# A change to a kernel

A Trainium2 kernel in raw Bass for eight cores. Each change is traced through the code before it is run; then its result is given, and at the end why.

## The inputs

From the reference program:

~~~python
D_MODEL = 2048
BATCH = 8
SEQ = 2048
DEPTH = 4
CHUNK = 64
QBLK = 128
EPS = 1e-6
A_HEADS = 8
A_NOPE = 128
A_ROPE = 64
A_VDIM = 128
A_QLORA = 512
A_KVLORA = 256
ROPE_THETA = 10000.0
B_HEADS = 8
B_HDIM = 128
B_PREV = 8
B_BAND = (B_PREV + 1) * CHUNK
REL_CLIP = 128
SG_WIDTH = D_MODEL
SG_GROUPS = 8
SG_LEN = 128
A_WIDTH = A_HEADS * A_VDIM
B_WIDTH = B_HEADS * B_HDIM
AB_WIDTH = A_WIDTH + B_WIDTH
AB_IN = A_QLORA + A_KVLORA + A_ROPE + 3 * B_WIDTH + AB_WIDTH
N_EVEN = (DEPTH + 1) // 2
N_ODD = DEPTH // 2
kernel_name = "hybrid_mla_bandattn_gmlp_sandwich_adaln"
def setup_inputs(seed: int = 0) -> dict:
    key = jax.random.key(seed)
    ks = jax.random.split(key, 20)
    f32 = jnp.float32
    nrm = lambda k, shp, s: jax.random.normal(k, shp, f32) * s
    return {
        "x": nrm(ks[0], (BATCH, SEQ, D_MODEL), 1.0),
        "c": nrm(ks[1], (BATCH, D_MODEL), 1.0),
        "w_mod": nrm(ks[2], (DEPTH, D_MODEL, 3 * D_MODEL), 0.5 * D_MODEL ** -0.5),
        "b_mod": nrm(ks[3], (DEPTH, 3 * D_MODEL), 0.01),
        "g_pre": 1.0 + nrm(ks[4], (DEPTH, D_MODEL), 0.05),
        "g_post": 1.0 + nrm(ks[5], (DEPTH, D_MODEL), 0.05),
        "ab_w_in": nrm(ks[6], (N_EVEN, D_MODEL, AB_IN), D_MODEL ** -0.5),
        "a_g_q": 1.0 + nrm(ks[7], (N_EVEN, A_QLORA), 0.05),
        "a_w_uq": nrm(ks[8], (N_EVEN, A_QLORA, A_HEADS * (A_NOPE + A_ROPE)), A_QLORA ** -0.5),
        "a_g_kv": 1.0 + nrm(ks[9], (N_EVEN, A_KVLORA), 0.05),
        "a_w_ukv": nrm(ks[10], (N_EVEN, A_KVLORA, A_HEADS * (A_NOPE + A_VDIM)), A_KVLORA ** -0.5),
        "b_rel_bias": nrm(ks[11], (N_EVEN, B_HEADS, 2 * REL_CLIP + 1), 0.5),
        "ab_w_out": nrm(ks[12], (N_EVEN, AB_WIDTH, D_MODEL), AB_WIDTH ** -0.5),
        "sg_w_in": nrm(ks[13], (N_ODD, D_MODEL, 3 * SG_WIDTH), D_MODEL ** -0.5),
        "sg_ln_g": 1.0 + nrm(ks[14], (N_ODD, SG_WIDTH), 0.05),
        "sg_ln_b": nrm(ks[15], (N_ODD, SG_WIDTH), 0.01),
        "sg_w_s": nrm(ks[16], (N_ODD, SG_GROUPS, SG_LEN, SG_LEN), 0.5 * SG_LEN ** -0.5),
        "sg_b_s": 1.0 + nrm(ks[17], (N_ODD, SG_GROUPS, SG_LEN), 0.05),
        "sg_w_out": nrm(ks[18], (N_ODD, SG_WIDTH, D_MODEL), SG_WIDTH ** -0.5),
    }
~~~

## The kernel

This version passes the check below. Parts that the changes do not touch are left out, as marked.

~~~python
import numpy as np
from contextlib import ExitStack
import concourse.bass as bass
import concourse.mybir as mybir
from concourse.bass_utils import run_bass_kernel_spmd
F32 = mybir.dt.float32
BF16 = mybir.dt.bfloat16
AF = mybir.ActivationFunctionType
ALU = mybir.AluOpType
S = 2048
D = 2048
DEPTH = 4
EPS = 1e-6
NEG = -30000.0
T16 = range(16)
NRING = 16
class Marks:
    def __init__(self):
        self.places = {}
        self.counting = True
    def put(self, key, name, value):
        if not self.counting:
            assert self.places[key] == (name, value), key
        else:
            assert key not in self.places, key
            self.places[key] = (name, value)
    def at(self, *key):
        if self.counting:
            return ("pe", 0)
        return self.places[key]
class Blank:
    def matmul(self, *a, **k):
        return self
# ... lines 34 to 37 left out
    def __init__(self, e, name, sems, marks):
        self.e = e
        self.name = name
        self.sems = sems
        self.marks = marks
        self.n = 0
        self.passed = {}
        self.dmas = 0
        self.landed = [0] * NRING
    def wait_ge(self, name, value):
        if value > self.passed.get(name, 0):
            self.passed[name] = value
            self.e.wait_ge(self.sems[name], value)
    def own(self):
        self.wait_ge(self.name, self.n)
    def done(self, ins, *key):
        ins.then_inc(self.sems[self.name], 1)
        self.n += 1
        if key:
            self.marks.put(key, self.name, self.n)
    def dma(self, o, i, *key, transpose=False):
        slot = self.dmas % NRING
        self.dmas += 1
        name = "%s_dma%d" % (self.name, slot)
        self.wait_ge(name, self.landed[slot])
        self.landed[slot] += 16
        if transpose:
            self.e.dma_start_transpose(out=o, in_=i).then_inc(self.sems[name], 16)
        else:
            self.e.dma_start(out=o, in_=i).then_inc(self.sems[name], 16)
        self.marks.put(key, name, self.landed[slot])
class Banks:
    def __init__(self):
        self.emptied = [None] * 8
        self.turn = 0
    def take(self, b, *event):
        before = self.emptied[b]
        self.emptied[b] = event
        return before
    def next(self):
        b = self.turn % 8
        self.turn += 1
        return b
VS = 130
QB, KB, VB, TBB, PTB, STG, TANH = 0, 8, 16, 26, 30, 38, 41
CKV2 = 26
ROPE_C = [3, 5, 7, 9]
LA = 3
# ... lines 86 to 101 left out
def make_jobs():
    jobs = []
    for n in range(16):
        for g in range(4):
            tl = head_tiles(n, g)
            ends = [max(k for k, e in enumerate(tl) if e[1] < 128 * j + 128 and e[2] > 128 * j) for j in range(4)]
            for idx, one in enumerate(tl):
                jobs.append((n, g, idx, [j for j in range(4) if ends[j] == idx], one))
    return jobs
MOD_BEFORE = {(0, 0): (0, 1), (0, 2): (0, 0), (1, 1): (0, 2), (1, 2): (1, 1), (1, 0): (1, 2), (2, 1): (1, 0),
              (2, 0): (2, 1), (2, 2): (2, 0), (3, 1): (2, 2), (3, 2): (3, 1), (3, 0): (3, 2)}
JOBS = make_jobs()
PV_END = len(JOBS) - 1
def in_y(n):
    return n >= 8 and (n - 8) % 4 < 2
class Plan:
    def __init__(self):
        self.steps = []
        self.banks = Banks()
        self.stat = 0
        self.mixy = {}
        self.modend = None
        self.build()
    def add(self, *step):
        self.steps.append(step)
    def st(self):
        self.stat += 1
        return 8 * ((self.stat - 1) % 8)
# ... lines 130 to 175 left out
        def scale(t):
            if t not in scaled:
                scaled.add(t)
                self.add("h0scale", t, self.st())
# ... lines 180 to 191 left out
    def modmm(self, m, buf, grow, b):
        before = self.banks.take(b, "modsum", *m)
        self.add("modmm", *m, buf, grow, b, before)
        if m[2] == 7 and grow == 42:
            self.modend = m
    def modfin(self):
        if self.modend:
            self.add("modfin", *self.modend, 42)
            self.modend = None
    def cq(self, l, t, hr, yr, late):
        b = self.banks.next()
        before = self.banks.take(b, "cq_n", l, t)
        self.add("cq", l, t, hr, yr, b, before, self.st(), late)
    def ckv_pass(self, l, hr, yr, behind):
        self.add("ckvset", l, yr)
        for t in range(16):
            b = self.banks.next()
            before = self.banks.take(b, "ckv_n", l, t)
            self.add("ckv", l, t, hr, yr, b, before, self.st())
            b = self.banks.next()
            before = self.banks.take(b, "qr_m2", l, t)
            self.add("qr", l, t, yr, b, before)
            behind(t)
    def even(self, l, hr, mods):
        yr = 1 - hr
        banks = self.banks
        n_a = len(mods) - 8
        state = {"busy": None, "load": 0, "mm": 0, "cur": -1}
        line = []
        def falloc():
            if not line:
                return banks.next()
            b = next(b for b in line if b != state["busy"])
            line.remove(b)
            line.append(b)
            return b
        def group(kind, n, x, count, cost):
            one = {"kind": kind, "n": n, "x": x, "count": count}
            return [(one, k, cost) for k in range(count)]
        def run(item):
            one, k, _ = item
            if one["kind"] == "load":
                if one["x"] < 4:
                    self.add("woutload", l, one["x"], hr)
                else:
                    self.add("wvload", l + 1, 0, hr)
                return
            if k == 0:
                one["b"] = falloc()
                state["busy"] = one["b"]
                one["before"] = banks.take(one["b"], "evac", l, one["kind"], one["n"], one["x"])
            self.add("fill", l, one, k, hr, yr)
            if k == one["count"] - 1:
                self.add("evac", l, one, yr)
                state["busy"] = None
                if line:
                    line.remove(one["b"])
                    line.append(one["b"])
        def gate(n, tg):
            return group("gate", n, tg, 64, 0.26)
        def qk(n, kind, tg):
            return group(kind, n, tg, 16 if n >= 8 else 4 if kind == "q" else 2, 1.0)
        def va(n, tg):
            return group("va", n, tg, 8, 0.26)
        def vb(p, t2):
            return group("vb", p, t2, 32, 0.51)
        def qkv_a(n):
            return [qk(n, "q", tg) for tg in range(4)] + [qk(n, "k", tg) for tg in range(4)] + [va(n, tg) for tg in range(4)]
        def fills(n):
# ... lines 261 to 284 left out
                    out += f
            if n == 13:
                for tg in range(4):
                    out += gate(14, tg)
                return out + [({"kind": "load", "x": 0}, 0, 0.0)]
            return out + gate(n + 1, 0)
        def mbuf(k):
            return ("W", 0, 8 * (k % 2)) if k < n_a else ("G", yr, 12)
        def m_load():
            k = state["load"]
            state["load"] += 1
            if k < 2:
                after = ("qrT", l, 15)
            elif k < n_a:
                after = ("modmm", *mods[k - 2])
            elif k == n_a:
                after = ("fill", l, "q", 7, 3)
            else:
                after = ("modmm", *mods[k - 1])
            self.add("modload", *mods[k], mbuf(k), after)
        def m_mm():
            k = state["mm"]
            state["mm"] += 1
            assert k >= n_a or state["cur"] < 6
            self.modmm(mods[k], mbuf(k), 30, falloc())
# ... lines 310 to 326 left out
        def behind(t):
            now = []
            if t in (7, 11):
                now = qk(0, "q", t // 4 - 1)
            elif t in (9, 13):
                now = qk(0, "k", t // 4 - 2) + va(0, t // 4 - 2)
            for f in now:
                run(f)
        self.add("ldw", l, 0, yr)
        self.add("ldg", l, 0)
        self.add("ldw", l, 1, yr)
        self.ckv_pass(l, hr, yr, behind)
        for k in range(2):
            m_load()
        self.add("ones", l, 0, yr)
        self.add("ones", l, 1, yr)
        for f in gate(0, 0) + qk(0, "q", 2) + qk(0, "q", 3) + gate(0, 1) + qk(0, "k", 2) + va(0, 2) + gate(0, 2) + qk(0, "k", 3) + va(0, 3) + gate(0, 3):
            run(f)
        line += [0, 1, 2, 6, 7]
        fl = []
        tot = em = 0.0
        hj = 0
        nj = len(JOBS)
        n_head = [40] * 8 + [28] * 8
        pc = {"n": 0, "s": 0}
        ob = {}
        left = {(n, g, j) for n in range(16) for g in range(4) for j in range(4)}
        pvs = []
        for x in range(nj):
            if True:
                n = JOBS[x][0]
                if n != state["cur"]:
                    while fl:
                        run(fl.pop(0))
                    state["cur"] = n
                    hj = 0
# ... lines 363 to 438 left out
        self.banks.turn = 0
    def odd(self, l, hr, mods, final):
        yr = 1 - hr
        banks = self.banks
# ... lines 443 to 445 left out
        def tmp(*event):
            k = tmps["n"] % 3
            tmps["n"] += 1
            before = tmp_free[k]
            tmp_free[k] = event
            return k, before
        def vtile(cg, t):
            b = banks.next()
            before = banks.take(b, "v_stat", l, cg, t)
            k, free = tmp("v_row", l, cg, t)
            self.add("vtile", l, cg, t, hr, b, before, k, free, self.st() if cg == 3 else 0)
        def vload(t):
            self.add("vload", l, t)
        def vnorm(t):
            self.add("vnorm", l, t)
        def mix(t):
            for q in range(4):
                b = banks.next()
                before = banks.take(b, "mix", l, t, q)
                fcs = range(4 * q, 4 * q + 4)
                late = [fc for fc in fcs if (fc, t // 4) in ug]
                k = free = None
                if late:
                    k, free = tmp("mixy", l, t, q)
                    self.mixy[(l, t, q)] = True
                self.add("mix", l, t, q, yr, b, before, late, k, free)
            sv.add(t)
        def unit(fc, tg):
            bg = banks.next()
            bu = banks.next()
            bg_before = banks.take(bg, "silu", l, fc, tg)
            bu_before = banks.take(bu, "unit", l, fc, tg)
            k, free = tmp("unit", l, fc, tg)
            nd = sum(1 for t in range(4 * tg, 4 * tg + 4) if t in sv)
            self.add("unit", l, fc, tg, hr, yr, bg, bg_before, bu, bu_before, k, free, nd)
            ug.add((fc, tg))
        def next_weights(p):
            if p + 1 < 4:
                self.add("wvload", l, p + 1, yr)
            elif p + 1 < 12:
                self.add("pairload", l, p + 1 - 4)
        def m_load(p):
            k = state["load"]
            state["load"] += 1
            a = (16 * ((p + 1) % 2) if p else 0) + 8 * (state["pl"] % 2)
            state["pl"] += 1
            state["buf"].append(a)
            if p == 0:
                after = ("hT", l, 15) if state["pl"] < 3 else ("modmm", *mods[k - 2])
            elif p == 1:
                after = ("modmm", *mods[k - 2])
            elif p < 5:
                after = ("vtile", l, p - 1, 15)
            else:
                after = ("unit_u", l, 2 * (p - 5) + 1, 3)
            self.add("modload", *mods[k], ("W", 0, a), after)
        def m_mm():
            k = state["mm"]
            state["mm"] += 1
            self.modmm(mods[k], ("W", 0, state["buf"].pop(0)), 42, banks.next())
        state = {"load": 0, "mm": 0, "mix": 0, "pl": 0, "buf": []}
        per = [2, 4, 2, 2, 2, 2, 2, 2, 2, 2, 2, 0] if mods else [0] * 12
        def mm_steps(p):
            if p < 2:
                return ((13, 15), (4, 5, 9, 10))[p]
            return (5, 7) if p < 4 else (2, 3)
        def one_mix():
            if state["mix"] < 16:
                t = state["mix"]
                if t + 1 < 16:
                    vnorm(t + 1)
                mix(t)
                if t + 2 < 16:
                    vload(t + 2)
                state["mix"] += 1
# ... lines 521 to 571 left out
def build():
    nc = bass.Bass("TRN2", target_bir_lowering=False)
    def din(name, shape, dt=F32):
        return nc.dram_tensor(name, list(shape), dt, kind="ExternalInput").ap()
    def dscr(name, shape, dt):
        return nc.dram_tensor(name, list(shape), dt).ap()
    x_in = din("x", [S, D])
    ccol = din("ccol", [128, 16])
    w_mod = din("w_mod", [4, D, 6144])
    b_mod = din("b_mod", [4, 6144])
    g_pre = din("g_pre", [4, D])
    g_post = din("g_post", [4, D])
    ab_w_in = din("ab_w_in", [2, D, 5952])
    a_g_q = din("a_g_q", [2, 512])
    a_w_uq = din("a_w_uq", [2, 512, 1536])
    a_g_kv = din("a_g_kv", [2, 256])
    a_w_ukv = din("a_w_ukv", [2, 256, 2048])
    tb43 = din("tb43", [2, 8, 128, 384])
    crep = din("crep", [128, 16])
    ab_w_out = din("ab_w_out", [2, D, D])
    sg_w_in = din("sg_w_in", [2, D, 6144])
    lng_col = din("lng_col", [128, 32])
    lnb_col = din("lnb_col", [128, 32])
    sg_w_s = din("sg_w_s", [2, 8, 128, 128])
    sg_b_s = din("sg_b_s", [2, 1024])
    sg_w_out = din("sg_w_out", [2, D, D])
    ropec = din("ropec", [128, 1024])
    ropes = din("ropes", [128, 1024])
    out = nc.dram_tensor("out", [S, D], F32, kind="ExternalOutput").ap()
    XS = [dscr("XA", [S, D], F32), dscr("XB", [S, D], F32)]
    X_OUT = [XS[1], XS[0], XS[1], out]
    X_IN = [x_in, XS[1], XS[0], XS[1]]
    MODROW = dscr("MODROW", [4, 3, D], F32)
    VR = dscr("VR", [S, D], F32)
    es = ExitStack()
    with es:
        def sb(name, shape, dt):
            return es.enter_context(nc.sbuf_tensor(name, list(shape), dt))
        RG = [sb("RG0", [128, 32768], BF16), sb("RG1", [128, 32768 + 64], BF16)]
        G = [RG[r][:, 0:32768].rearrange("p (k t) -> p k t", t=2048) for r in range(2)]
        W = sb("W", [128, 16384], BF16)
        R = sb("R", [128, 11 * 2048], BF16)
        PS = es.enter_context(nc.psum_tensor("PS", [128, 4096], F32))
        csrep = sb("csrep", [128, 16], BF16)
        acc = sb("acc", [128, 512], F32)
        mrow = sb("mrow", [128, 192], BF16)
        mone = sb("mone", [128, 64], BF16)
        st = sb("st", [128, 64], F32)
        st2 = sb("st2", [128, 32], F32)
        crep_t = sb("crep_t", [128, 16], F32)
        ccol_t = sb("ccol_t", [128, 16], F32)
        sems = {n: es.enter_context(nc.semaphore(n + "_done")) for n in ("pe", "act", "dve", "pool")}
        for n in ("sp", "pool"):
            for k in range(NRING):
                sems["%s_dma%d" % (n, k)] = es.enter_context(nc.semaphore("%s_dma%d" % (n, k)))
        marks = Marks()
        at = marks.at
        plan = Plan()
        steps = plan.steps
        def Rb(a, n):
            return R[:, a * 512:(a + n) * 512]
        def Rf(a, n):
            return Rb(a, n).bitcast(F32)
        def Wb(a, n):
            return W[:, a * 512:(a + n) * 512]
        def Wf(a, n):
            return Wb(a, n).bitcast(F32)
        def bank(b):
            return PS[:, b * 512:(b + 1) * 512]
        def tile(t):
            return slice(t * 128, (t + 1) * 128)
        def tgs(tg):
            return slice(tg * 512, (tg + 1) * 512)
        def strip_rows(v):
            return v.rearrange("(j c) -> j c", c=512).unsqueeze(1).to_broadcast([4, 32, 512])
        def rep_row(v):
            return v.unsqueeze(0).to_broadcast([128, v.shape[0]])
        def kcols(v, c):
            return v.rearrange("p (k c) -> p k c", c=c)
        def krows(src):
            return src.rearrange("(k p) c -> p k c", p=128)
        def mod_view(buf):
            kind, a, k = buf
            return Wb(k, 8) if kind == "W" else RG[a][:, k * 2048:(k + 2) * 2048]
        def x0_view(t):
            k = (6, 7, 0, 1)[t] if t < 4 else 2 + t % 4
            return RG[1][:, k * 4096:(k + 1) * 4096].bitcast(F32)
        def ht0_view(t):
            return (Rb(24, 4), Wb(16, 4), Wb(20, 4))[t % 3]
        def x_view(l, t):
            return (Rf(24, 8), Rf(32, 8), Wf(16 if l % 2 else 0, 8))[(t + 2) % 3]
        def ht_view(l, t):
            return (Rb(40, 4), Wb(24 if l % 2 else 8, 4))[t % 2]
        def cq_stage(t, yr):
            k = t % 6
            return G[yr][:, 1 + k // 3, (k % 3) * 512:(k % 3 + 1) * 512]
        def v_view(n, yr):
            x = n % 2
            if in_y(n):
                c = 14 * 2048 + x * 16 * VS
                return RG[yr][:, c:c + 16 * VS].rearrange("p (t d) -> p t d", d=VS)
            u = (VB + 5 * x) * 512
            return R[:, u:u + 16 * VS].rearrange("p (t d) -> p t d", d=VS)
        def qb(n):
            return Rb(QB + 4 * (n % 2), 4)
        def kb(n):
            return Rb(KB + 4 * (n % 2), 4)
        def ptb(x):
            return Rb(PTB + x % 8, 1)
        def gate_w(n):
            return kcols(Wb(16 + 4 * (n % 2) if n < 15 else 0, 4), 128)
        def qk_w(n, kind):
            if n < 8:
                a = 24 + 2 * (n % 2)
                return kcols(Wb(a, 1), 128) if kind == "q" else kcols(Wb(a + 1, 1), 256)[:, :, 0:128]
            return kcols(Wb(4 * (n % 2) + (0 if kind == "q" else 8), 4), 128)
        def va_w(n):
            return kcols(Wb(25 + 2 * (n % 2), 1), 256)[:, :, 128:256]
        def wv_view(cg, yr):
            return kcols(Wb(16 * (cg % 2), 16), 512) if cg else G[yr][:, :, 0:512]
        def rope_cos(t):
            return Rf(12, 4)[:, t * 64:(t + 1) * 64]
        def rope_sin(t):
            return Rf(21, 4)[:, t * 64:(t + 1) * 64]
        def rope_m1(t, yr):
            return G[yr][:, 6, (t % 2) * 1024:(t % 2 + 1) * 1024].bitcast(F32)
        def rope_m2(t):
            return Rf(4 + 2 * (t % 2), 2)
        def pair_views(pr):
            a = 16 * (pr % 2)
            return kcols(Wb(a, 8), 256), kcols(Wb(a + 8, 8), 256)
        BST = Rf(6, 2)
        E = Rf(32, 8).rearrange("p (c i) -> p c i", i=128)
# ... lines 705 to 708 left out
        def pe_program(q):
            e = q.e
            for step in steps:
                kind = step[0]
                if kind == "modmm":
                    l, k, s, buf, _, b, before = step[1:]
                    q.wait_ge(*at("csrep"))
                    q.wait_ge(*at("modload", l, k, s))
                    if before:
                        q.wait_ge(*at(*before))
# ... lines 719 to 725 left out
                elif kind == "cq":
# ... lines 727 to 731 left out
                    for kc in range(16):
                        wv = Rb(28 + kc, 1) if l == 0 else G[yr][:, kc, 1536:2048]
                        ins = e.matmul(bank(b), G[hr][:, kc, tile(t)], wv, start=kc == 0, stop=kc == 15)
                    q.done(ins, "cq", l, t)
                elif kind == "ckv":
                    l, t, hr, yr, b, before, _ = step[1:]
                    q.wait_ge(*at("wckv", l))
                    q.wait_ge(*at(*before))
                    for kc in range(16):
                        ins = e.matmul(bank(b)[:, 0:320], G[hr][:, kc, tile(t)], Wb(0, 10)[:, kc * 320:(kc + 1) * 320], start=kc == 0, stop=kc == 15)
                    q.done(ins, "ckv", l, t)
                elif kind == "qr":
                    l, t, yr, b, before = step[1:]
                    q.wait_ge(*at("cqT", l, t))
                    q.wait_ge(*at(*before))
                    for kc in range(4):
                        q.wait_ge(*at("wuqr", l, kc))
                        ins = e.matmul(bank(b), G[yr][:, 12 + kc, tile(t)], Wb(12 + kc, 1), start=kc == 0, stop=kc == 3)
                    q.done(ins, "qr", l, t)
                elif kind == "fill":
                    l, one, k, hr, yr = step[1:]
                    what, n, x, b = one["kind"], one["n"], one["x"], one["b"]
                    H, Y = G[hr], G[yr]
                    if k == 0:
                        q.wait_ge(*at(*one["before"]))
                    if what == "gate":
                        if k == 0:
                            q.wait_ge(*at("ldg", l, n))
                        j, kc = k // 16, k % 16
                        ins = e.matmul(bank(b)[:, j * 128:(j + 1) * 128], H[:, kc, tile(4 * x + j)], gate_w(n)[:, kc, :], start=kc == 0, stop=kc == 15)
                    elif what in ("q", "k"):
                        if k == 0:
# ... lines 764 to 771 left out
                        else:
                            if k == 0:
                                for t in range(4 * x, 4 * x + 4):
                                    q.wait_ge(*at("ckvT", l, t, 0))
                                    q.wait_ge(*at("ckvT", l, t, 1))
                            rhs = Y[:, 8, tgs(x)] if k == 0 else Rb(CKV2, 4)[:, tgs(x)]
                        ins = e.matmul(bank(b), qk_w(n, what)[:, k, :], rhs, start=k == 0, stop=k == one["count"] - 1)
                    elif what == "va":
                        if k == 0:
                            q.wait_ge(*at("ldw", l, n, "k"))
                            for t in range(4 * x, 4 * x + 4):
                                q.wait_ge(*at("ckvT", l, t, 0))
                                q.wait_ge(*at("ckvT", l, t, 1))
                        j, kc = k // 2, k % 2
                        t = 4 * x + j
# ... lines 787 to 795 left out
                elif kind == "score":
                    l, x, b, before, yr = step[1:]
                    n, g, idx, ends, (kt, c0, c1, how) = JOBS[x]
                    Y = G[yr]
                    q.wait_ge(*at("consts"))
                    q.wait_ge(*at(*before))
                    q.wait_ge(*at("evac", l, "q", n, g))
# ... lines 803 to 805 left out
                    if n < 8:
                        rc, kc = ROPE_C[n // 2], 10 + n % 2
                        q.wait_ge(*at("krT", l, kt))
                        for t in range(4 * g, 4 * g + 4):
                            q.wait_ge(*at("qrT", l, t))
                        e.matmul(ps, kb(n)[:, tile(kt)], qb(n)[:, qs], start=True, stop=False)
                        if how == "d":
# ... lines 813 to 820 left out
                elif kind == "pv":
# ... lines 822 to 828 left out
                    if n < 8:
                        q.wait_ge(*at("evac", l, "va", n, kt // 4))
                    else:
                        q.wait_ge(*at("evac", l, "vb", (n - 8) // 2, kt // 2))
# ... lines 833 to 894 left out
        def act_program(q):
            e = q.e
            def root(c, n, *key):
                q.own()
                q.done(e.activation(out=st[:, c + 1:c + 2], in_=st[:, c:c + 1], func=AF.Sqrt, bias=EPS, scale=1.0 / n), *key)
            for step in steps:
# ... lines 901 to 911 left out
                elif kind == "cq":
# ... lines 913 to 916 left out
                    elif l == 0:
                        q.wait_ge(*at("h0", 2 + t // 3))
                    q.done(e.activation(out=cq_stage(t, yr), in_=bank(b), func=AF.Square, accum_out=st[:, c:c + 1]))
                    root(c, 512, "cq_root", l, t)
                elif kind == "ckv":
                    l, t, hr, yr, b, _, c = step[1:]
                    tmp = G[yr][:, 4, (t % 4) * 512:(t % 4 + 1) * 512].bitcast(F32)
                    q.wait_ge(*at("ckv", l, t))
                    if t >= 4:
                        q.wait_ge(*at("ckv_n", l, t - 4))
                    q.done(e.activation(out=tmp[:, 0:256], in_=bank(b)[:, 0:256], func=AF.Square, accum_out=st[:, c:c + 1]))
                    root(c, 256, "ckv_root", l, t)
                elif kind == "evac":
                    l, one, yr = step[1:]
                    what, n, x, b = one["kind"], one["n"], one["x"], one["b"]
                    if what == "q":
                        continue
                    q.wait_ge(*at("fill", l, what, n, x))
                    if n == 1 and what in ("k", "va"):
                        q.wait_ge(*at("qr_m2", l, 15))
                    if what == "gate":
                        if n or x:
                            q.wait_ge(*at("evac", l, "gate", n - (x == 0), (x - 1) % 4))
                        q.done(e.activation(out=Rf(TANH, 2), in_=bank(b), func=AF.Tanh, scale=0.5), "tanh", l, n, x)
                    elif what == "k":
                        q.done(e.activation(out=kb(n)[:, tgs(x)], in_=bank(b), func=AF.Copy), "evac", l, what, n, x)
                    elif what == "va":
                        q.done(e.activation(out=v_view(n, yr)[:, 4 * x:4 * x + 4, 0:128], in_=bank(b).rearrange("p (j d) -> p j d", d=128), func=AF.Copy),
                               "evac", l, what, n, x)
                    else:
# ... lines 947 to 1003 left out
        def dve_program(q):
            e = q.e
            def recip(c, n=1):
                q.done(e.reciprocal(st[:, c + 2:c + 3], st[:, c + 1:c + 2]))
                q.own()
            for step in steps:
# ... lines 1010 to 1082 left out
                elif kind == "ckv":
# ... lines 1084 to 1092 left out
                    if t >= 4:
                        q.wait_ge(*at("ckvT", l, t - 4, 0))
                        q.wait_ge(*at("ckvT", l, t - 4, 1))
                        q.wait_ge(*at("krT", l, t - 4))
                    q.done(e.tensor_tensor(tmp[:, 0:64], kr, rope_cos(t), ALU.mult))
                    q.done(e.tensor_tensor(tmp[:, 64:128].rearrange("p (a c) -> p a c", c=32), kr.rearrange("p (a c) -> p a c", c=32)[:, ::-1, :],
# ... lines 1099 to 1101 left out
                    q.done(e.tensor_tensor(sg[:, 448:512], tmp[:, 0:64], tmp[:, 64:128], ALU.add), "kr_rot", l, t)
                    q.wait_ge(*at("gkv", l))
                    q.done(e.scalar_tensor_tensor(sg[:, 0:256], bank(b)[:, 0:256], st[:, c + 2:c + 3], Wf(30, 1), ALU.mult, ALU.mult), "ckv_n", l, t)
                elif kind == "qr":
                    l, t, yr, b, _ = step[1:]
                    m1, m2 = rope_m1(t, yr), rope_m2(t)
                    q.wait_ge(*at("qr", l, t))
                    if t >= 2:
                        q.wait_ge(*at("qr_rot", l, t - 2))
                    q.done(e.tensor_tensor(m1.rearrange("p (h c) -> p h c", c=64), bank(b).rearrange("p (h c) -> p h c", c=64),
                                           rope_cos(t).unsqueeze(1).to_broadcast([128, 8, 64]), ALU.mult))
# ... lines 1113 to 1129 left out
                elif kind == "evac":
# ... lines 1131 to 1135 left out
                    elif what == "q":
                        q.wait_ge(*at("fill", l, what, n, x))
                        if n == 1:
                            q.wait_ge(*at("qr_rot", l, 15))
                        q.done(e.tensor_copy(qb(n)[:, tgs(x)], bank(b)), "evac", l, what, n, x)
                    elif what == "vb":
# ... lines 1142 to 1246 left out
                            q.done(ins)
                elif kind == "unit":
                    l, fc, tg, hr, yr, bg, _, bu, _, k, free, nd = step[1:]
                    q.wait_ge(*at("silu", l, fc, tg))
                    q.wait_ge(*at("unit_u", l, fc, tg))
                    if nd:
                        q.wait_ge(*at("unit_sv", l, fc, tg))
                    q.done(e.tensor_tensor(G[yr][:, fc, tgs(tg)], bank(bu), Rf(2 * k, 2), ALU.mult), "unit", l, fc, tg)
        def pool_program(q):
            e = q.e
            for step in steps:
                kind = step[0]
                if kind == "modload":
                    l, k, s, buf, after = step[1:]
                    if after:
                        q.wait_ge(*at(*after))
                        if after[0] == "qrT":
                            q.wait_ge(*at("krT", after[1], 15))
                            q.wait_ge(*at("ckvT", after[1], 15, 0))
                            q.wait_ge(*at("ckvT", after[1], 15, 1))
                        if after[0] == "hT":
                            q.wait_ge(*at("xstore", l - 2, 15))
                    q.dma(kcols(mod_view(buf), 2048), krows(w_mod[l, s * 256:(s + 1) * 256, k * 2048:(k + 1) * 2048]), "modload", l, k, s)
                elif kind == "wcq":
                    l, hr = step[1:]
                    if l == 0:
                        q.dma(kcols(Rb(28, 16), 512), krows(ab_w_in[0, :, 0:512]), "wcq", 0)
                    else:
                        q.wait_ge(*at("unit_u", l - 1, 15, 3))
                        q.dma(G[hr][:, :, 1536:2048], krows(ab_w_in[l // 2, :, 0:512]), "wcq", l)
                elif kind == "rest":
                    l = step[1]
# ... lines 1279 to 1281 left out
                    for kc in range(4):
                        q.dma(kcols(Wb(12 + kc, 1), 64), a_w_uq[l // 2, kc * 128:(kc + 1) * 128, :].rearrange("p (h c) -> p h c", c=192)[:, :, 128:192], "wuqr", l, kc)
                elif kind == "qr":
                    l, t, yr, b, _ = step[1:]
                    k = t % 4
                    m1, m2 = rope_m1(t, yr), rope_m2(t)
                    q.wait_ge(*at("qr_m2", l, t))
                    if t >= 4:
                        q.wait_ge(*at("qrT", l, t - 4))
                    else:
                        for u in (9, 10, 11, 15):
                            q.wait_ge(*at("cqT", l, u))
                    q.done(e.tensor_tensor(G[yr][:, 2, k * 512:(k + 1) * 512], m1, m2, ALU.add), "qr_rot", l, t)
                elif kind == "ldw":
                    l, n, yr = step[1:]
                    i = l // 2
                    if n < 8:
                        a = 24 + 2 * (n % 2)
                        if n >= 2:
                            q.wait_ge(*at("fill", l, "va", n - 2, 3))
                        elif l == 0:
                            q.wait_ge(*at("modrow", 0, 1))
# ... lines 1304 to 1317 left out
                elif kind == "ldg":
# ... lines 1319 to 1321 left out
                    elif n >= 2:
                        q.wait_ge(*at("fill", l, "gate", n - 2, 3))
                    elif l == 0:
                        for t in (13, 14, 15):
# ... lines 1326 to 1330 left out
                elif kind == "ldv":
# ... lines 1332 to 1334 left out
                    else:
                        q.wait_ge(*at("fill", l, "va", 7, 3))
                        q.wait_ge(*at("modrow", l + 1, 2))
                    q.dma(kcols(Wb(24, 8), 256), krows(ab_w_in[l // 2, :, 2880 + p * 256:2880 + (p + 1) * 256]), "ldv", l, p)
                elif kind == "woutload":
                    l, cg, hr = step[1:]
                    if cg == 0:
                        q.wait_ge(*at("fill", l, "gate", 14, 3))
                        q.wait_ge(*at("fill", l, "vb", 3, 7))
                        q.dma(kcols(Wb(16, 16), 512), krows(ab_w_out[l // 2, :, 0:512]), "wout", l, 0)
                    else:
                        q.wait_ge(*at("fill", l, "gate", 15, 3))
                        q.dma(G[hr][:, :, tgs(cg)], krows(ab_w_out[l // 2, :, tgs(cg)]), "wout", l, cg)
                elif kind == "wvload":
                    l, cg, yr = step[1:]
                    if cg == 0:
                        q.wait_ge(*at("fill", l - 1, "gate", 15, 3))
                    elif cg == 1:
                        q.wait_ge(*at("out", l - 1, 15, 3))
# ... lines 1354 to 1401 left out
        def sp_program(q):
            for step in steps:
# ... lines 1404 to 1418 left out
                elif kind == "modmm":
                    l, k, s, buf, ga, b, _ = step[1:]
                    if s == 0:
# ... lines 1422 to 1424 left out
                        if (l, k) in ((0, 2), (3, 1)):
                            q.wait_ge(*at("ckv_n", max(0, l - 1), 15))
                        late = ga == 30 and k != 0
                        if ga == 42:
# ... lines 1429 to 1472 left out
                elif kind == "loadx":
# ... lines 1474 to 1478 left out
                    elif l % 2 == 0:
                        if t == 0:
                            q.wait_ge(*at("fill", l, "gate", 15, 3))
                            q.wait_ge(*at("wout", l, 2))
                        else:
# ... lines 1484 to 1506 left out
                elif kind == "cqput":
                    l, t, yr = step[1:]
                    q.wait_ge(*at("cq_n", l, 15))
                    q.dma(G[yr][:, 12:16, tile(t)], cq_stage(t, yr), "cqT", l, t, transpose=True)
                elif kind == "rope":
                    l = step[1]
                    if l:
                        q.wait_ge(*at("h", l - 1, 15))
                    else:
                        q.wait_ge(*at("h0", 15))
                    q.dma(Rf(12, 4), ropec[:, :], "ropec", l)
                    if not l:
                        q.wait_ge(*at("hT", 0, 15))
                    q.dma(Rf(21, 4), ropes[:, :], "ropes", l)
                elif kind == "ckv":
                    l, t, hr, yr, b, _, c = step[1:]
                    sg = G[yr][:, 1, (t % 4) * 512:(t % 4 + 1) * 512]
                    q.wait_ge(*at("ckv_n", l, t))
                    q.dma(G[yr][:, 8, tile(t)].unsqueeze(1), sg[:, 0:128], "ckvT", l, t, 0, transpose=True)
                    q.dma(Rb(CKV2, 4)[:, tile(t)].unsqueeze(1), sg[:, 128:256], "ckvT", l, t, 1, transpose=True)
                    q.dma(G[yr][:, 10:12, tile(t)], sg[:, 256:512], "krT", l, t, transpose=True)
                elif kind == "qr":
                    l, t, yr = step[1:4]
                    q.wait_ge(*at("qr_rot", l, t))
                    q.dma(G[yr][:, 3:10:2, tile(t)], G[yr][:, 2, (t % 4) * 512:(t % 4 + 1) * 512], "qrT", l, t, transpose=True)
                elif kind == "ldtb":
                    l, m = step[1:]
                    if m >= 2:
                        q.wait_ge(*at("bias", l, max(x for x, job in enumerate(JOBS) if job[0] == m + 6 and job[4][3] >= 3)))
                    else:
                        q.wait_ge(*at("fill", l, "va", 7, 3))
                    q.dma(Rf(TBB + 2 * (m % 2), 2)[:, 0:384], tb43[l // 2, m], "tb_raw", l, m)
                elif kind == "fin":
                    l, x, h, b, s, c, yr = step[1:]
                    if h == 1:
                        n, g = JOBS[x][:2]
                        q.wait_ge(*at("fin", l, n, g, 0))
                        q.wait_ge(*at("fin", l, n, g, 1))
                        q.dma(G[yr][:, n, tgs(g)].rearrange("p (j t) -> p j t", t=128), Rb(STG + s % 3, 1), "yT", l, n, g, transpose=True)
                elif kind == "out":
                    l, t = step[1:3]
# ... lines 1548 to 1592 left out
            def _(e):
                pe_program(Queue(e, "pe", sems, marks))
            @block.scalar
            def _(e):
                act_program(Queue(e, "act", sems, marks))
            @block.vector
            def _(e):
                dve_program(Queue(e, "dve", sems, marks))
            @block.gpsimd
            def _(e):
                pool_program(Queue(e, "pool", sems, marks))
            @block.sync
            def _(e):
                sp_program(Queue(e, "sp", sems, marks))
    return nc
def _host_inputs(inputs, b):
# ... lines 1609 to 1611 left out
    def col(v):
        return np.ascontiguousarray(np.asarray(v, dtype=f).reshape(-1, 128).T)
    def cols(m):
        return np.ascontiguousarray(np.concatenate([col(m[l]) for l in range(m.shape[0])], axis=1))
# ... lines 1616 to 1619 left out
    TB = tab[:, :, idx]
# ... lines 1621 to 1624 left out
    tb43[:, :, 64:128, 256:384] = TB[:, :, :, 64:192]
    crep = np.ascontiguousarray(np.broadcast_to(tab[:, :, 256].reshape(1, 16), (128, 16)), dtype=f)
    half = 32
    freqs = (10000.0 ** (-np.arange(half, dtype=f) / f(half))).astype(f)
    ang = (np.arange(S, dtype=f)[:, None] * freqs[None, :]).astype(f)
    co, si = np.cos(ang).astype(f), np.sin(ang).astype(f)
    def tiles(m):
        return np.ascontiguousarray(m.reshape(16, 128, 64).transpose(1, 0, 2).reshape(128, 1024), dtype=f)
    d = {
        "x": x, "ccol": col(c),
        "w_mod": inputs["w_mod"], "b_mod": inputs["b_mod"],
        "g_pre": inputs["g_pre"], "g_post": inputs["g_post"],
        "ab_w_in": inputs["ab_w_in"], "a_g_q": inputs["a_g_q"], "a_w_uq": inputs["a_w_uq"],
        "a_g_kv": inputs["a_g_kv"], "a_w_ukv": inputs["a_w_ukv"],
        "tb43": tb43, "crep": crep, "ab_w_out": inputs["ab_w_out"],
        "sg_w_in": inputs["sg_w_in"], "lng_col": cols(np.asarray(inputs["sg_ln_g"])), "lnb_col": cols(np.asarray(inputs["sg_ln_b"])),
        "sg_w_s": inputs["sg_w_s"], "sg_b_s": np.asarray(inputs["sg_b_s"], dtype=f).reshape(2, 1024), "sg_w_out": inputs["sg_w_out"],
        "ropec": tiles(np.concatenate([co, co], 1)), "ropes": tiles(np.concatenate([-si, si], 1)),
    }
    return {k: np.ascontiguousarray(np.asarray(v, dtype=f)) for k, v in d.items()}
_NC = {}
def kernel(**inputs):
    inputs = {k: np.asarray(v) for k, v in inputs.items()}
    if DEPTH not in _NC:
        _NC[DEPTH] = build()
    nc = _NC[DEPTH]
    shared = None
    in_maps = []
    for b in range(8):
        m = _host_inputs(inputs, b) if shared is None else dict(shared)
        if shared is None:
            shared = m
        else:
            m["x"] = np.ascontiguousarray(inputs["x"][b], dtype=np.float32)
            m["ccol"] = np.ascontiguousarray(np.asarray(inputs["c"][b], dtype=np.float32).reshape(-1, 128).T)
        in_maps.append(m)
    res = run_bass_kernel_spmd(nc, in_maps, core_ids=list(range(8)))
    return np.stack([np.asarray(r["out"]) for r in res.results], axis=0).astype(np.float32)
~~~

## The check

Each version is built for the chip and then run in the instruction-level simulator with its race detector on. The run must end, and the outputs must be finite and agree with the reference within bounds. A version can fail by a data race, a semaphore race, a deadlock, NaN or inf, wrong values, a read of memory that it has not written, or a refusal by the build. The simulator fills memory that was never written with NaN and refuses most reads of bytes that still belong to an earlier tile.

## Change 1, to the kernel above

~~~diff
--- before.py
+++ after.py
@@ -211,7 +211,15 @@
             b = self.banks.next()
             before = self.banks.take(b, "qr_m2", l, t)
             self.add("qr", l, t, yr, b, before)
+            if t >= 2:
+                self.turn(l, t - 2, yr)
             behind(t)
+        self.turn(l, 14, yr)
+    def turn(self, l, t, yr):
+        bc = self.banks.next()
+        c_before = self.banks.take(bc, "ckvT", l, t, 1)
+        bq = self.banks.next()
+        self.add("turn", l, t, yr, bc, c_before, bq, self.banks.take(bq, "qrT", l, t))
     def even(self, l, hr, mods):
         yr = 1 - hr
         banks = self.banks
@@ -294,7 +302,7 @@
             k = state["load"]
             state["load"] += 1
             if k < 2:
-                after = ("qrT", l, 15)
+                after = ("qr", l, 15)
             elif k < n_a:
                 after = ("modmm", *mods[k - 2])
             elif k == n_a:
@@ -338,9 +346,12 @@
         self.ckv_pass(l, hr, yr, behind)
         for k in range(2):
             m_load()
+        for f in gate(0, 0):
+            run(f)
+        self.turn(l, 15, yr)
         self.add("ones", l, 0, yr)
         self.add("ones", l, 1, yr)
-        for f in gate(0, 0) + qk(0, "q", 2) + qk(0, "q", 3) + gate(0, 1) + qk(0, "k", 2) + va(0, 2) + gate(0, 2) + qk(0, "k", 3) + va(0, 3) + gate(0, 3):
+        for f in qk(0, "q", 2) + qk(0, "q", 3) + gate(0, 1) + qk(0, "k", 2) + va(0, 2) + gate(0, 2) + qk(0, "k", 3) + va(0, 3) + gate(0, 3):
             run(f)
         line += [0, 1, 2, 6, 7]
         fl = []
@@ -596,6 +607,7 @@
     sg_b_s = din("sg_b_s", [2, 1024])
     sg_w_out = din("sg_w_out", [2, D, D])
     ropec = din("ropec", [128, 1024])
+    eye = din("eye", [128, 128])
     ropes = din("ropes", [128, 1024])
     out = nc.dram_tensor("out", [S, D], F32, kind="ExternalOutput").ap()
     XS = [dscr("XA", [S, D], F32), dscr("XB", [S, D], F32)]
@@ -619,6 +631,7 @@
         st = sb("st", [128, 64], F32)
         st2 = sb("st2", [128, 32], F32)
         crep_t = sb("crep_t", [128, 16], F32)
+        ident = sb("ident", [128, 128], BF16)
         ccol_t = sb("ccol_t", [128, 16], F32)
         sems = {n: es.enter_context(nc.semaphore(n + "_done")) for n in ("pe", "act", "dve", "pool")}
         for n in ("sp", "pool"):
@@ -748,6 +761,20 @@
                         q.wait_ge(*at("wuqr", l, kc))
                         ins = e.matmul(bank(b), G[yr][:, 12 + kc, tile(t)], Wb(12 + kc, 1), start=kc == 0, stop=kc == 3)
                     q.done(ins, "qr", l, t)
+                elif kind == "turn":
+                    l, t, yr, bc, c_before, bq, q_before = step[1:]
+                    s0 = (t % 4) * 512
+                    q.wait_ge(*at("ident"))
+                    q.wait_ge(*at("ckv_n", l, t))
+                    q.wait_ge(*at(*c_before))
+                    for k in range(2):
+                        ins = e.matmul(bank(bc)[:, k * 128:(k + 1) * 128], G[yr][:, 1, s0 + k * 128:s0 + (k + 1) * 128], ident[:], start=True, stop=True)
+                    q.done(ins, "ckv_turn", l, t)
+                    q.wait_ge(*at("qr_rot", l, t))
+                    q.wait_ge(*at(*q_before))
+                    for k in range(4):
+                        ins = e.matmul(bank(bq)[:, k * 128:(k + 1) * 128], G[yr][:, 2, s0 + k * 128:s0 + (k + 1) * 128], ident[:], start=True, stop=True)
+                    q.done(ins, "qr_turn", l, t)
                 elif kind == "fill":
                     l, one, k, hr, yr = step[1:]
                     what, n, x, b = one["kind"], one["n"], one["x"], one["b"]
@@ -926,6 +953,13 @@
                         q.wait_ge(*at("ckv_n", l, t - 4))
                     q.done(e.activation(out=tmp[:, 0:256], in_=bank(b)[:, 0:256], func=AF.Square, accum_out=st[:, c:c + 1]))
                     root(c, 256, "ckv_root", l, t)
+                elif kind == "turn":
+                    l, t, yr, bc, _, bq, _ = step[1:]
+                    q.wait_ge(*at("ckv_turn", l, t))
+                    q.done(e.activation(out=G[yr][:, 8, tile(t)], in_=bank(bc)[:, 0:128], func=AF.Copy), "ckvT", l, t, 0)
+                    q.done(e.activation(out=Rb(CKV2, 4)[:, tile(t)], in_=bank(bc)[:, 128:256], func=AF.Copy), "ckvT", l, t, 1)
+                    q.wait_ge(*at("qr_turn", l, t))
+                    q.done(e.activation(out=G[yr][:, 3:10:2, tile(t)], in_=bank(bq).rearrange("p (k c) -> p k c", c=128), func=AF.Copy), "qrT", l, t)
                 elif kind == "evac":
                     l, one, yr = step[1:]
                     what, n, x, b = one["kind"], one["n"], one["x"], one["b"]
@@ -1256,14 +1290,12 @@
             e = q.e
             for step in steps:
                 kind = step[0]
-                if kind == "modload":
+                if kind == "consts":
+                    q.dma(ident[:], eye[:, :], "ident")
+                elif kind == "modload":
                     l, k, s, buf, after = step[1:]
                     if after:
                         q.wait_ge(*at(*after))
-                        if after[0] == "qrT":
-                            q.wait_ge(*at("krT", after[1], 15))
-                            q.wait_ge(*at("ckvT", after[1], 15, 0))
-                            q.wait_ge(*at("ckvT", after[1], 15, 1))
                         if after[0] == "hT":
                             q.wait_ge(*at("xstore", l - 2, 15))
                     q.dma(kcols(mod_view(buf), 2048), krows(w_mod[l, s * 256:(s + 1) * 256, k * 2048:(k + 1) * 2048]), "modload", l, k, s)
@@ -1521,14 +1553,8 @@
                 elif kind == "ckv":
                     l, t, hr, yr, b, _, c = step[1:]
                     sg = G[yr][:, 1, (t % 4) * 512:(t % 4 + 1) * 512]
-                    q.wait_ge(*at("ckv_n", l, t))
-                    q.dma(G[yr][:, 8, tile(t)].unsqueeze(1), sg[:, 0:128], "ckvT", l, t, 0, transpose=True)
-                    q.dma(Rb(CKV2, 4)[:, tile(t)].unsqueeze(1), sg[:, 128:256], "ckvT", l, t, 1, transpose=True)
+                    q.wait_ge(*at("kr_rot", l, t))
                     q.dma(G[yr][:, 10:12, tile(t)], sg[:, 256:512], "krT", l, t, transpose=True)
-                elif kind == "qr":
-                    l, t, yr = step[1:4]
-                    q.wait_ge(*at("qr_rot", l, t))
-                    q.dma(G[yr][:, 3:10:2, tile(t)], G[yr][:, 2, (t % 4) * 512:(t % 4 + 1) * 512], "qrT", l, t, transpose=True)
                 elif kind == "ldtb":
                     l, m = step[1:]
                     if m >= 2:
@@ -1639,6 +1665,7 @@
         "tb43": tb43, "crep": crep, "ab_w_out": inputs["ab_w_out"],
         "sg_w_in": inputs["sg_w_in"], "lng_col": cols(np.asarray(inputs["sg_ln_g"])), "lnb_col": cols(np.asarray(inputs["sg_ln_b"])),
         "sg_w_s": inputs["sg_w_s"], "sg_b_s": np.asarray(inputs["sg_b_s"], dtype=f).reshape(2, 1024), "sg_w_out": inputs["sg_w_out"],
+        "eye": np.eye(128, dtype=f),
         "ropec": tiles(np.concatenate([co, co], 1)), "ropes": tiles(np.concatenate([-si, si], 1)),
     }
     return {k: np.ascontiguousarray(np.asarray(v, dtype=f)) for k, v in d.items()}
~~~

### Trace

1. Hunks in order.
 - `ckv_pass`: a `turn` step for t-2 after `qr` t, before `behind(t)`; turn 14 at the end. `turn` takes two PSUM banks.
 - `m_load`: `after` for k < 2 becomes `("qr", l, 15)`, a PE mark.
 - `even`: gate(0,0) runs first, then turn 15, then `ones`, then the rest.
 - `eye` DRAM input, `ident` SBUF [128,128] BF16 (256 bytes per partition).
 - PE `turn`: two matmuls into bank bc, four into bq, marks `ckv_turn`, `qr_turn`.
 - ACT `turn`: three copies, marks `ckvT` 0/1 and `qrT`.
 - Pool: `consts` loads `ident` by a DMA; three waits leave `modload`.
 - SP: the `ckvT` and `qrT` DMA transposes go; `krT` now waits on `kr_rot`.
 - Host: `eye` array.

2. Mark names. `ckvT` l,t,0 and l,t,1 and `qrT` l,t were put by SP DMAs; they are now put by ACT, once per t. Turns cover t = 0..13 in the loop (t-2 for t = 2..15), 14 at the end, 15 in `even`: sixteen, no repeats. `ckv_turn`, `qr_turn`, `ident` are new names, each put once if `consts` occurs once in the plan. The score branch waits `at("consts")`, so the step or a mark of that name exists; the step's adding line is left out. Pool's previous chain began `if kind == "modload"`, and a later `elif kind == "consts"` could sit in the omitted part, which would be shadowed; that is unseen.

3. The ident load: `q.dma(ident[:], eye[:, :], "ident")` casts F32 to BF16. The Trainium skill's DMA page allows casts only from GpSimd; this is the pool queue. Legal. Key is ("ident",), matching `at("ident")`.

4. Matmul operands: stationary `G[yr][:,1,s0+k*128:...]` [128 t,128 c], moving ident; out = stationary.T @ I = [c,t], which is the transpose. PSUM F32, 128 columns at k*128. `start=True` each: the skill says this clears bits of the whole bank but not data; nothing accumulates, so four in one bank keep their values. Exact for bf16 values times one, provided sources are finite.

5. Layout. The old `ckvT` 0 gave G[yr][:,8,tile(t)] from sg[:,0:128]; the new gives the same from bc columns 0..127. CKV2 likewise from 128..255. The old `qrT` wrote [:, 3:10:2, tile(t)], 4 chunks (3,5,7,9), chunk k from columns k*128; the new output `[128,4,128]` matches bq rearranged (k c). Correct.

6. `kr_rot`: does it cover sg[:,256:512]? krT reads 256..511. The rot writes 448:512; lines between (`1099 to 1101`) may write others, in queue order before `kr_rot`. DVE semaphore value of `kr_rot` counts all earlier DVE completions, so earlier writes into 256:448 are covered. Does anything after it write sg[:,256:512]? The only printed later write is sg[:,0:256]. `ckv_n` used to be the mark; `kr_rot` was put already, since `"kr_rot", l, t` exists. Columns 256..447 not written by the rot would be set by `ckvset` or the omitted lines; the former is on some queue with its own ordering. If `ckvset` clears sg columns on another engine, DVE's rot at t = 0 would need a wait, or SP had it. Formerly the DMA waited `ckv_n` only, and DVE order between `kr_rot` and `ckv_n` added only `at("gkv", l)`. Could the zeroing in `ckvset` be known through gkv? The gkv load is a DMA; no printed line ties them. A DVE `ckvset` would precede in the same queue and is counted.

7. Sg reuse. sg slot t%4 is rewritten by DVE at t+4: waits `ckvT` l,t,0/1 and `krT`. ACT ckvT means bank bc read after `ckv_turn`, so PE reads of sg are done. Closed by `q.wait_ge(*at("ckvT", l, t - 4, 0))`. The G[yr][:,2] slot: pool at t waits `at("qrT", l, t-4)`, ACT's after `qr_turn`. Closed.

8. Deadlock check. Step order at t: ckv t, qr t, turn t-2. PE at turn t-2 waits `ckv_n` t-2 and `qr_rot` t-2. DVE ckv at t=4 waits `ckvT` 0, from turn 0, in the steps of t=2. DVE at qr t=2 waits `qr_rot` 0; fine. Pool qr t=4 waits `qrT` 0; done by turn 0. Does PE turn t-2 need anything after? `qr_rot` t-2 on pool: needs qr_m2 t-2 and `qrT` t-6, both earlier. ACT ckv t: waits `ckv_n` t-4, earlier. ACT turn t-2 waits PE turn. All dependencies point to earlier steps or the same step.

9. Pool queue blocking: is any step placed before qr in Pool waiting on a later one? `ldw` l,0; `ldg` l,0; `ldw` l,1 stand before ckv_pass and are unchanged. modload k<2 waits ("qr",l,15), earlier in step order.

10. The modload guard, where three waits were removed. The target is `("W", 0, 8*(k%2))`: Wb(0,8) for k=0, Wb(8,8) for k=1, that is W blocks 0..15. Who uses them? Wb(0,10) is wckv, read by PE `ckv` up to t=15; Wb(12+kc,1) is wuqr, read by `qr` 15. PE mark `qr` 15 implies all earlier PE matmuls finished, as MATMULs complete in program order. Blocks 10, 11 are not printed as used here. Does the removal of krT matter? krT writes G[yr] 10:12, not W. So the weights argument closes: `after = ("qr", l, 15)` covers every reader in W 0..15. Blocks 16 and up hold gate weights. 

11. Yet the removed waits may have ordered something else. Pool later: `ones` l,0/1 (engine unseen; perhaps pool or DVE) writes v columns in `v_view` at VB = 16 and 21 of R. v_view(0): R columns 16*512 + 2080 → blocks 16..20.06; v_view(1): 21..25.06. rope_sin is Rf(21,4), read by DVE in ckv and qr up to t=15. If `ones` 1 ran on Pool, its guard against rope_sin readers had come through `qrT` 15 → `qr_rot` 15 → `qr_m2` 15 or its own omitted wait. Pool itself executes qr_rot 15 after waiting `qr_m2` 15 on the Pool queue, and `kr_rot`/`ckv` 15 on DVE precede qr_m2 15 in DVE order. So covered even then. Block 25's tail (32 columns, 12800..12831) is not in CKV2 (26). Fine.

12. Removed waits and later DMA transposes by SP: other Pool DMAs after modload that relied on krT 15 or the transposes having landed. `modload` to ("G", yr, 12): G[yr][12..13], k ≥ n_a, after `fill q 7 3` or modmm. G[yr] chunks 12..15 hold cqT, read by PE. Fine. `ldw` n=2 waits `fill va 0 3`; W 24/25. `ldw` n ≥ 8 goes to W 0.., its waits are omitted. No link to krT.

13. Other readers of G[yr] rows written by yT etc.: yT n writes G[yr][:, n]. n=0 writes row 0, n=1 writes row 1 (sg staging, ckv). krT reads sg row 1 for t=12..15 on SP; yT is also an SP DMA, and the skill says DMAs through the same engine are not ordered. yT n=1 needs `fin` n=1, which needs scores that `q.wait_ge(*at("krT", l, kt))` — head 0 scores cover all kt, so krT 0..15 have landed. Row 2 staging: PE turn reads before head 2. Row 8: ckvT 0 read through head 7. All closed.

14. PSUM banks. The Banks rotor: `take(bc, "ckvT", l, t, 1)`: the second ACT copy ends after the first on the strict FIFO ACT queue, with the own semaphore counting both. `take(bq, "qrT", l, t)`. PE waits `*at(*c_before)` and `*at(*q_before)`. Both are unconditional, while `modmm` has `if before:`; could before be None? For l=0, cq passes take banks first with sixteen `next()`s, all eight filled; `ckv` also unconditionally waits. Closed.
 Other users with `take`: `ckv` takes "ckv_n" only, while ACT also reads that bank for Square; ckv_n follows ckv_root, so fine. `qr` takes "qr_m2".

15. `line += [0, 1, 2, 6, 7]` fixes the fill banks from then; banks 3, 4, 5 go to pv via take with before events. The turn counter resets only later. In the `ckv_pass` each t uses 4 banks rather than 2, plus `behind`; the sequence does not matter, since every reuse waits. But is a group left open across a turn? `falloc` with line empty is `banks.next()`; each `run` group completes (for f in now: run(f)) before turn; gate(0,0) has 64 items all run before turn 15. No turn lands in a half-filled bank. But the take of an event whose put comes later in step order could deadlock: fill "evac" is put in its own steps. For q, evac is DVE; for gate, "evac" mark by DVE or so after tanh.

16. Now the evac ordering against turns: behind(t) at t=7: `qk(0,"q",0)` needs `cqT`. At t=9: k tg 0, needs ckvT t 0..3, turned by t=5. At t=13: k tg 1 needs 4..7, done. After: q 2, 3, k 2 needs 8..11; k 3 needs 12..15; turn 15 precedes. ok. gate(0,0) before turn 15: gate evac needs only H and weights; DVE gate evac target? Row 0 of G[yr], read from R TANH = 41,42 blocks and the bank. No dependence on turn.

17. Question: do ACT turn writes collide with live data? Row 8, rows 3,5,7,9 of G[yr], tile(t), and Rb(26,4). These had been written by SP with no extra waits other than DVE/pool marks: the old ckvT DMA waited only `ckv_n` t, the old qrT only `qr_rot` t. New ACT chain passes through the same marks: ACT ← `ckv_turn` ← `ckv_n`; `qr_turn` ← `qr_rot`. But SP-queue waits came earlier too: SP had waited on other things before, for instance `rope` (`h` l-1 15) and cqput `cq_n` l 15, xstore loads. The SP transposes were behind `q.wait_ge(*at("cq_n", l, 15))`. ACT's writes come after PE `qr` t' ≥ t, which waits `cqT`, after PE's wait on `ckv_n` t (behind cq_n 15), and after its own ckv chain. Row 1,2 cq_stage: k = t%6, rows 1 and 2, columns up to 1536. sg at row 1 is written by DVE ckv t; omitted guards there, unchanged; pool waits `cqT` 9,10,11,15 before row 2.
 CKV2 blocks 26..29: in l=0, wcq lives in Rb(28,16), read by PE cq; ACT after PE ckv, so closed by MATMUL order. x_view Rf(24,8), blocks 24..31, for l ≥ 2's previous odd layer, and ht0_view Rb(24,4) for l=0: these are read by stores/transposes DMAs (`hT`). wckv/`ckv` PE matmul reads G[hr] for tile t after hT t... For t=0, ACT writes Rb(26..)[tile 0], so block 26 first 128 columns, while hT of later tiles must have read block 24..27 of R. PE cq for all t precede ckv if cq 0..15 precede; each PE cq t waits `hT` t, so hT all landed. PE qr 0 waits `cqT`. Closed. 

18. But gkv: `Wf(30,1)` and block 30 lie elsewhere. `rope_m2(t)` = Rf(4+2(t%2),2), tmp row 4, m1 row 6: rows 4, 6 are not odd; fine. Rows 3,5,7,9 by l=0: x0_view lives in RG[1]; yr for l=0 is 1−hr; x0 slots are chunks k*4096 → rows. Slot k=2..5 covers rows 4..11, slot 1 rows 2,3. They are read by h0 steps; `cq` on ACT waits `h0`. All h0 precede hT 15, which is settled before `cq_n` 15. Closed.

19. Alignment of PSUM and ACT: reading PSUM in F32, writing BF16 to SBUF, is fine. Strided row-3:10:2 output: element steps 2*2048 = 4096, AP [P,4,128] on dim 0 partition: legal. Bank conflict: ACT reads bc while PE writes bq, distinct as consecutive `next()` values. After `ckv_turn`, PE goes to bq. Distinct.

20. Is PE waiting for `ckv_n`, DVE, then ACT ordering against `ckv_root`? ACT order: ckv t (root t), turn t-2, so root t is before; DVE ckv t needs root t, ACT at turn t-2 waits for PE turn t-2, which is after PE qr t, waiting `wuqr`, `cqT` t and bank before. The bank before for qr t at t=2: banks freed by earlier events. With 4 per t, the eighth bank back is at two t's earlier: e.g. ckv t takes a bank last held by t-2's ckv ("ckv_n" t-2), qr's by qr t-2, bc's by turn t-4; all earlier steps. At `behind` shifts, bc could land on ckv's bank t-1 or such; still an earlier step. Turn t-2 could take a bank last given to ... ckv t? Only eight nexts back, no.

21. ACT evac hazard n=1: `if n == 1 and what in ("k","va")` waits `qr_m2` 15. Head 0: kb(0) = Rb(8,4), qb(0)= Rb(0,4); rope_m2 blocks 4..7, cos at 12..15. k 1 = 12. fine. Row 14 v uses n≥8.

22. In l=2, `modload` k<2 with earlier release: after `qr` 15 rather than `qrT` 15. `mods` modmm use banks; bank b in pool's modfin... no. Does Pool's earlier `modload` displace? Position unchanged. Also SP `modmm` steps: rely on `ckv_n` waits: `if (l, k) in ((0, 2), (3, 1)): q.wait_ge(*at("ckv_n", max(0,l-1), 15))`, explicit. For other mods, SP previously having passed `ckv_n` in its own "ckv" step gave an implicit order; now SP passes `kr_rot`. Which buffer does that wait guard? SP modmm with s == 0 loads something (b_mod, g rows) into a place probably Wf(30,1) where gkv sat, last read by DVE's `ckv_n` 15. That wait exists for those (l,k); is it emitted still? `wait_ge` skips only if passed has ≥ value, that is, if SP has already waited for a count at least as late, so the order holds whether or not the wait is issued. For (l,k) elsewhere the order is after later mods. Good: the explicit line closes it, and mods beginning at even layers are (0,2) for l=0 and, for l=2, first presumably (3,1) by `MOD_BEFORE`.

23. SP removed waits on `qr_rot`: later SP transfers that leaned on it. ldtb to Rf(26,..) waits `fill va 7 3`: all CKV2 readers. `yT` n=0 row 0. STG blocks 38..40 by DVE. Nothing printed remains open. SP startup of l≥1: `rope` waits `h` l-1 15: unrelated.

24. Uses of ACT queue marks: `at("qrT")` in score, `at("krT")`. In the omitted fill lines (764 to 771) q waits likely `cqT`. Unseen. Omitted `ldw`, `ldg`, `startup` could mention `qrT`/`ckvT` keys; the keys still exist.

25. SBUF space: ident adds 256 bytes. RG 65536 + 65664, W 32768, R 45056, csrep 32, acc 2048, mrow 384, mone 128, st 256, st2 128, crep 64, ccol 64 = 212128; plus 256 = 212384. Usable is about 212,800. It fits, about 400 bytes spare. If small tensors pad to 32 bytes, all sizes are already multiples.

26. DMA pool slot ring: `ident` takes one slot; slot waits use `landed`. In the two-pass Marks, counts agree. The pool DMA of ident of 128 rows is fine. `consts` step position: if it stood after the first turn in step order Pool would block: Pool at consts is reached only after earlier Pool steps; PE turn 0 waits `ident`. If `consts` came after ckv_pass in the plan, Pool's qr 4 would wait `qrT` 0, which needs ident: deadlock. Its adding line is in omitted `startup`, or possibly elsewhere; the name and score's wait suggest the start, and `crep` loads belong there. Not shown.

27. Weighing: no fault is established. The riskiest new access is the earlier W load under `("qr", l, 15)`, closed by MATMULs completing in order past every `Wb(0,10)` and `Wb(12+kc,1)` reader; next, `krT` on `kr_rot`, closed by DVE's counted queue. The unseen place of `consts` is the main remaining doubt. The forecast is that it passes.

Verdict before the run: it passes the check (chance of passing: 77 in 100).

### Result

The version passed the check. It also gave the right result on a Trainium2 chip.

## Why change 1 passed

A near version failed with a data race:

~~~text
RaceCondition: Serialization hazard (transpose DMA then transpose DMA): the earlier instruction completes at semaphore $116 >= 64 and engine Activation has only waited for $116 >= 48 when the current instruction issues; two descriptor streams (different issuing engines or SWDGE queues) may have crossbar transposes in flight at the same time. On trn2 both complete with status ok while whole source rows can land in the wrong columns of both destinations. Make that engine wait for the value the earlier instruction completes at, its full completion count: a smaller count, or waiting only until the earlier instruction has issued, is not enough.
Earlier instruction:
[cut]
~~~

From that version to this one (the hunks that bear on the fault; 6 others are left out):

~~~diff
--- before.py
+++ after.py
@@ -623,7 +632,8 @@
         st2 = sb("st2", [128, 32], F32)
         crep_t = sb("crep_t", [128, 16], F32)
+        ident = sb("ident", [128, 128], BF16)
         ccol_t = sb("ccol_t", [128, 16], F32)
         sems = {n: es.enter_context(nc.semaphore(n + "_done")) for n in ("pe", "act", "dve", "pool")}
-        for n in ("sp", "pool", "act"):
+        for n in ("sp", "pool"):
             for k in range(NRING):
                 sems["%s_dma%d" % (n, k)] = es.enter_context(nc.semaphore("%s_dma%d" % (n, k)))
@@ -752,4 +762,18 @@
                         ins = e.matmul(bank(b), G[yr][:, 12 + kc, tile(t)], Wb(12 + kc, 1), start=kc == 0, stop=kc == 3)
                     q.done(ins, "qr", l, t)
+                elif kind == "turn":
+                    l, t, yr, bc, c_before, bq, q_before = step[1:]
+                    s0 = (t % 4) * 512
+                    q.wait_ge(*at("ident"))
+                    q.wait_ge(*at("ckv_n", l, t))
+                    q.wait_ge(*at(*c_before))
+                    for k in range(2):
+                        ins = e.matmul(bank(bc)[:, k * 128:(k + 1) * 128], G[yr][:, 1, s0 + k * 128:s0 + (k + 1) * 128], ident[:], start=True, stop=True)
+                    q.done(ins, "ckv_turn", l, t)
+                    q.wait_ge(*at("qr_rot", l, t))
+                    q.wait_ge(*at(*q_before))
+                    for k in range(4):
+                        ins = e.matmul(bank(bq)[:, k * 128:(k + 1) * 128], G[yr][:, 2, s0 + k * 128:s0 + (k + 1) * 128], ident[:], start=True, stop=True)
+                    q.done(ins, "qr_turn", l, t)
                 elif kind == "fill":
                     l, one, k, hr, yr = step[1:]
@@ -931,10 +955,10 @@
                     root(c, 256, "ckv_root", l, t)
                 elif kind == "turn":
-                    l, t, yr = step[1:]
-                    if t % 2 == 0:
-                        q.wait_ge(*at("kr_rot", l, t))
-                        q.dma(G[yr][:, 10:12, tile(t)], G[yr][:, 1, (t % 4) * 512 + 256:(t % 4 + 1) * 512], "krT", l, t, transpose=True)
-                    q.wait_ge(*at("qr_rot", l, t))
-                    q.dma(G[yr][:, 3:10:2, tile(t)], G[yr][:, 2, (t % 4) * 512:(t % 4 + 1) * 512], "qrT", l, t, transpose=True)
+                    l, t, yr, bc, _, bq, _ = step[1:]
+                    q.wait_ge(*at("ckv_turn", l, t))
+                    q.done(e.activation(out=G[yr][:, 8, tile(t)], in_=bank(bc)[:, 0:128], func=AF.Copy), "ckvT", l, t, 0)
+                    q.done(e.activation(out=Rb(CKV2, 4)[:, tile(t)], in_=bank(bc)[:, 128:256], func=AF.Copy), "ckvT", l, t, 1)
+                    q.wait_ge(*at("qr_turn", l, t))
+                    q.done(e.activation(out=G[yr][:, 3:10:2, tile(t)], in_=bank(bq).rearrange("p (k c) -> p k c", c=128), func=AF.Copy), "qrT", l, t)
                 elif kind == "evac":
                     l, one, yr = step[1:]
@@ -1532,9 +1554,6 @@
                     l, t, hr, yr, b, _, c = step[1:]
                     sg = G[yr][:, 1, (t % 4) * 512:(t % 4 + 1) * 512]
-                    q.wait_ge(*at("ckv_n", l, t))
-                    q.dma(G[yr][:, 8, tile(t)].unsqueeze(1), sg[:, 0:128], "ckvT", l, t, 0, transpose=True)
-                    q.dma(Rb(CKV2, 4)[:, tile(t)].unsqueeze(1), sg[:, 128:256], "ckvT", l, t, 1, transpose=True)
-                    if t % 2:
-                        q.dma(G[yr][:, 10:12, tile(t)], sg[:, 256:512], "krT", l, t, transpose=True)
+                    q.wait_ge(*at("kr_rot", l, t))
+                    q.dma(G[yr][:, 10:12, tile(t)], sg[:, 256:512], "krT", l, t, transpose=True)
                 elif kind == "ldtb":
                     l, m = step[1:]
~~~

The easiest place to break is the crossbar. The change takes `ckvT` and `qrT` off the DMA queue, and any transpose issued from a second engine would need a full-completion wait on SP's transposes.

Here the printed transposes (`krT`, `cqT`, `yT`) all stay on SP: `q.dma(G[yr][:, 10:12, tile(t)], sg[:, 256:512], "krT", l, t, transpose=True)`. `ckvT` and `qrT` become PE matmuls against `ident[:]` with Activation copies out of PSUM, so Activation issues no transposing DMA there, and the ring is made only `for n in ("sp", "pool")`.

The near version issued `qrT`, and `krT` for even t, from Activation behind `kr_rot` and `qr_rot`, with no wait on SP's transposes in the printed hunk, while SP issued both `ckvT` transposes and the odd `krT`. The message shows Activation having waited for 48 where the earlier transpose completes at 64. That earlier one is likely an SP transpose; the pair is cut.

The deciding rule is in the message and in the Trainium skill's DMA page: a later transposing stream must wait for the earlier stream's full count. The near version on a chip: not run. The kernel before the change likewise has all printed transposes on SP.

The trace in hindsight. Steps 7, 8, 10 and 14 decided it: staging reuse, step order, the earlier weight load behind `("qr", l, 15)`, and PSUM bank reuse. Two asides are wrong, and nothing turned on them: step 24 lists `krT` among the Activation marks, though SP's DMA still puts it, and step 10 gives all W blocks from 16 up to gate weights, though `gate_w` takes 16 to 23 there and `qk_w` starts at 24. The SBUF sum recounts to 212384 of about 212,800 bytes, about 400 spare. The trace never asked which engines issue transposing DMAs, the rule the near version broke; steps 12 and 13 touched only DMA order. The pass settles step 26's doubt over where `consts` stands, since a late one would have deadlocked, and step 2's over a shadowed Pool branch. Steps 6, 11, 22 and 26 leaned on left-out lines or a presumption.

To carry over. When transposes are moved off one DMA queue, list every engine that still issues a transposing DMA; if there is more than one, look for a wait on the other stream's full completion count, since waits on the compute marks that feed the source do not give it.
